# A change to a kernel

A Trainium2 kernel in raw Bass. Each change is traced through the code before it is run; then its result is given, and at the end why.

## The inputs

From the reference program:

~~~python
D_MODEL = 1024
BATCH = 1
SEQ = 512
DEPTH = 2
SSM_WIDTH = D_MODEL // 4
MLSTM_WIDTH = D_MODEL // 4
NSA_WIDTH = D_MODEL // 2
D_MIX = SSM_WIDTH + MLSTM_WIDTH + NSA_WIDTH
SSM_GROUP = 16
SSM_GROUPS = SSM_WIDTH // SSM_GROUP
SSM_STATE = 64
DT_MIN = 1e-3
DT_MAX = 1e-1
MLSTM_HEADS = 4
MLSTM_HEAD_DIM = MLSTM_WIDTH // MLSTM_HEADS
MLSTM_CHUNK = 128
MLSTM_CONV = 4
NSA_HEAD_DIM = 64
NSA_HEADS = NSA_WIDTH // NSA_HEAD_DIM
NSA_KV_GROUPS = 2
NSA_KV_WIDTH = NSA_KV_GROUPS * NSA_HEAD_DIM
CMP_BLOCK = 32
CMP_STRIDE = 16
CMP_HIDDEN = 256
SEL_BLOCK = 64
SEL_TOPN = 8
WINDOW = 256
Q_BLOCK = 128
FORCE_SCORE = 1e4
NEG_INF = -1e30
ROPE_THETA = 500000.0
ROPE_DIMS = NSA_HEAD_DIM // 4
D_FF = 4 * D_MODEL
EPS = 1e-6
D_IN = SSM_WIDTH + 4 * MLSTM_WIDTH + 2 * MLSTM_HEADS + NSA_WIDTH + 6 * NSA_KV_WIDTH + 3 * NSA_HEADS
kernel_name = 'hybrid_s5_mlstm_nsa_sandwich'
F32 = jnp.float32
~~~

The reference program's inputs, by name, type and shape:

~~~text
x: float32 [1, 512, 1024]
positions: int32 [1, 512]
ln_mix_pre: float32 [2, 1024]
ln_mix_post: float32 [2, 1024]
ln_mlp_pre: float32 [2, 1024]
ln_mlp_post: float32 [2, 1024]
w_in: float32 [2, 1024, 2592]
w_out: float32 [2, 1024, 1024]
ssm_lambda_re: float32 [2, 16, 64]
ssm_lambda_im: float32 [2, 16, 64]
ssm_b_re: float32 [2, 16, 64, 16]
ssm_b_im: float32 [2, 16, 64, 16]
ssm_c_re: float32 [2, 16, 16, 64]
ssm_c_im: float32 [2, 16, 16, 64]
ssm_d: float32 [2, 256]
ssm_log_dt: float32 [2, 16]
ssm_w_glu: float32 [2, 256, 256]
mlstm_conv: float32 [2, 4, 512]
mlstm_b_i: float32 [2, 4]
mlstm_b_f: float32 [2, 4]
cmp_pe_k: float32 [2, 32, 64]
cmp_w1_k: float32 [2, 2048, 256]
cmp_w2_k: float32 [2, 256, 64]
cmp_pe_v: float32 [2, 32, 64]
cmp_w1_v: float32 [2, 2048, 256]
cmp_w2_v: float32 [2, 256, 64]
gn_ssm: float32 [2, 256]
gn_mlstm: float32 [2, 256]
gn_nsa: float32 [2, 512]
mlp_w1: float32 [2, 1024, 4096]
mlp_w2: float32 [2, 4096, 1024]
~~~

## The kernel

This version passes the check below. Parts that the changes do not touch are left out, as marked.

~~~python
from contextlib import ExitStack
import concourse.bass as bass
from concourse import mybir
F32 = mybir.dt.float32
F32R = mybir.dt.float32r
I32 = mybir.dt.int32
ALU = mybir.AluOpType
ACT = mybir.ActivationFunctionType
AX = mybir.AxisListType.X
P = 128
DEPTH, D, T = 2, 1024, 512
NT = T // P
KD = D // P
SSM, MLS, NSA = D // 4, D // 4, D // 2
# ... lines 15 to 17 left out
MH, HD, KCONV = 4, 64, 4
NH, NGR = NSA // HD, 2
R = NH // NGR
CB, CS_, CHID = 32, 16, 256
NCMP = T // CS_ - CB // CS_ + 1
# ... lines 23 to 30 left out
ZV, ZO, ZI, ZFG, ZQ = 0, MLS, 2 * MLS, 2 * MLS + MH, 2 * MLS + 2 * MH
ZKC = ZQ + NSA
GW = NGR * HD
ZVC, ZKS, ZVS, ZKW, ZVW = (ZKC + n * GW for n in range(1, 6))
ZG = ZKC + 6 * GW
R_PRE, R_MLP, R_GN, R_D, R_CONV = 0, 8, 16, 24, 26
# ... lines 37 to 40 left out
NROW = R_DT + NJ
# ... lines 42 to 52 left out
COMPRESSED, SELECTED, WINDOW = range(3)
# ... lines 54 to 91 left out
def build(nc, t, out):
    ctx = ExitStack()
    with ctx:
        at = [nc.sbuf_base]
        place = {}
        def over(name, shape, under, dt=F32):
            return nc.alloc_sbuf_tensor_at(name, shape, dt, offset=place[under])
        def sb(name, shape, dt=F32):
            place[name] = at[0]
            size = 4
            for n in shape[1:]:
                size *= n
            size = (size + 31) // 32 * 32
            tensor = nc.alloc_sbuf_tensor_at(name, shape, dt, offset=at[0])
            at[0] += size
            return tensor
# ... lines 108 to 118 left out
        mask = sb("mask", [P, 512])
        wmask = sb("wmask", [P, 384])
        cmask = sb("cmask", [P, NT, 32])
# ... lines 122 to 131 left out
        sel2 = sb("sel2", [MH, 2, P])
        keep = sb("keep", [MH, T])
# ... lines 134 to 141 left out
        pcol = sb("pcol", [P, NROW])
        dt8 = sb("dt8", [NROW, 2])
        gateb = sb("gateb", [MH, 2])
        wglu = sb("wglu", [P, 2, SSM])
        w2c = sb("w2c", [P, 2, 2, HD])
# ... lines 147 to 152 left out
        su = sb("su", [P, 2, T])
        qkr = sb("qkr", [P, 4, KCONV - 1 + T])
        ytok = over("ytok", [P, NT, MLS + NSA], "fbuf")
        work = at[0]
        vr = sb("vr", [P, NJ, T])
        vi = over("vi", [P, NJ, T], "fbuf")
# ... lines 159 to 162 left out
        bTl = over("bTl", [P, 4, P], "bd", F32R)
        place["behind gpost"] = place["gpost"] + 2 * T * 4
        suh = over("suh", [P, 2, T], "gpost", F32R)
        sul = over("sul", [P, 2, T], "behind gpost", F32R)
        cb = sb("cb", [P, 2, 2, P])
        cT = sb("cT", [P, 2, 2, P])
        tmp = sb("tmp", [P, 4, T])
        s5_end = at[0]
        at[0] = work
        tang = sb("tang", [P, NJ, L + 1])
        tnum = sb("tnum", [P, NJ, L + 1])
        assert at[0] <= work + NJ * T * 4
        tred = over("tred", [P, NJ, L + 1], "fbuf")
# ... lines 176 to 181 stand in the diff
        so = sb("so", [P, NT, MLS])
        rows = over("rows", [MH, 8, T], "xl")
        msr = sb("msr", [MH, NT])
        colt = sb("colt", [P, 4, NT, MH])
        cst = sb("cst", [P, 2, HD + 1])
        dec = sb("dec", [P, 2, NT])
        mden = sb("mden", [P, 2, NT, MH])
        mtmp = sb("mtmp", [P, MH, HD + 1])
        mls_end = at[0]
        at[0] = work
        qa = over("qa", [P, NT, R, NGR, HD], "xh")
        flat = over("flat", [P, 2, CB // 2, NGR, NCMP], "wl")
        qh = sb("qh", [P, R, T], F32R)
# ... lines 195 to 201 stand in the diff
        place["behind ytok"] = place["fbuf"] + NT * (MLS + NSA) * 4
        hg = over("hg", [P, 4, NGR * NCMP], "behind ytok")
        place["behind rtmp"] = place["behind qa"] + 4 * NT * NH * ROT * 4
        gate = over("gate", [P, NT, 3 * NH], "behind rtmp")
        am = sb("am", [P, 4, 12])
        cf = sb("cf", [P, 2, 12])
        diag = over("diag", [P, 2, 3, R, P], "xl", F32R)
        place["behind diag"] = place["xl"] + 2 * 3 * R * P * 4
        kch = over("kch", [P, NGR, P], "behind diag", F32R)
        place["behind kch"] = place["behind diag"] + NGR * P * 4
        kcl = over("kcl", [P, NGR, P], "behind kch", F32R)
        pT = over("pT", [P, 4, R, P], "xh")
        prod = sb("prod", [P, 2, R, 3, HD])
        junkz = over("junkz", [P, 512], "z")
        gsq = over("gsq", [P, NT, MLS + NSA], "z")
# ... lines 217 to 219 left out
        fh = sb("fh", [P, FF // 2 // P, T], F32R)
        fl = sb("fl", [P, FF // 2 // P, T], F32R)
        act_t = sb("act_t", [P, 2, T])
        sq_t = sb("sq_t", [P, 2, T])
        mlp_end = at[0]
        ps = [ctx.enter_context(nc.psum_tensor(f"ps{n}", [P, 512], F32)) for n in range(8)]
# ... lines 226 to 228 left out
            assert numbers == list(range(numbers[0], numbers[0] + len(numbers)))
            return made, range(numbers[0], numbers[0] + len(numbers))
        once, _ = sems("x_landed pool_made rope_ready rope_trig setup_steps stored")
        s, layer_sems = sems("""
            rows_landed params_landed raw_landed0 raw_landed1 raw_landed2 raw_landed3 raw_landed4 raw_landed5
            w_hi w_lo w_used whole_used evacuated f_sum f_gain
# ... lines 235 to 242 stand in the diff
            g_sq g_ms g_rt g_y""")
        raw_landed = [s[f"raw_landed{n}"] for n in range(NRAW)]
        def chain(engine, semaphore):
            count = [0]
            def link(instruction):
                count[0] += 1
                instruction.then_inc(semaphore, 1)
                engine.wait_ge(semaphore, count[0])
            return link
        wmaskT_f = over("wmaskT_f", [P, 3, P], "z")
        cmaskT_f = over("cmaskT_f", [P, NT, P], "su")
        with nc.Block() as block:
# ... lines 255 to 261 left out
            def _(pool):
                link = chain(pool, once["pool_made"])
# ... lines 264 to 266 left out
                for tile, value in ((ident, 0.0), (mask, 0.0), (wmask, 0.0), (cmask, 0.0), (cvalid, 1.0), (nident, 0.0),
# ... lines 268 to 275 left out
                keep_where(mask[:, 384:512], [[-1, P]], 0, 1, NEG)
                keep_where(wmask[:, 256:384], [[-1, P]], 0, 1, NEG)
                keep_where(wmask[:, 0:128], [[1, P]], -1, -1, NEG)
                keep_where(cmask[:], [[P, NT], [-CS_, 32]], 1 - CB, 1, NEG)
# ... lines 280 to 284 left out
                keep_where(cmaskT_f[:], [[0, NT], [0, P]], NCMP - 1, -1, NEG)
# ... lines 286 to 319 left out
        with nc.Fori(0, DEPTH) as layer:
            with nc.Block() as block:
# ... lines 322 to 343 left out
                in_banks = [4, 2, 4, 4, 4, 4]
# ... lines 345 to 360 left out
                N_VA = 4 + 1 + 2 * NT + 2
                @block.sync
                def _(sp):
                    def load(tile, src, slow=False, landed="params_landed"):
                        params.append(sp.dma_start(tile, src, allow_slow_non_contiguous=slow).then_inc(s[landed], 16))
                    def load_unit(n):
                        src, kind, width = units[n]
# ... lines 368 to 373 left out
                    for row, src in (
                        (R_PRE, t["ln_mix_pre"][layer].rearrange("(k p) -> k p", p=P)),
                        (R_MLP, t["ln_mlp_pre"][layer].rearrange("(k p) -> k p", p=P)),
                        (R_GN, t["gn_ssm"][layer].rearrange("(k p) -> k p", p=P)),
                        (R_GN + 2, t["gn_mlstm"][layer].rearrange("(k p) -> k p", p=P)),
                        (R_GN + 4, t["gn_nsa"][layer].rearrange("(k p) -> k p", p=P)),
                        (R_D, t["ssm_d"][layer].rearrange("(k p) -> k p", p=P)),
                        (R_CONV, t["mlstm_conv"][layer].rearrange("k (c p) -> (k c) p", p=P)),
# ... lines 382 to 397 left out
                    load(w2c[:, 0], t["cmp_w2_k"][layer].rearrange("(c p) n -> p c n", p=P))
                    load(w2c[:, 1], t["cmp_w2_v"][layer].rearrange("(c p) n -> p c n", p=P))
# ... lines 400 to 409 left out
                def _(pool):
                    def split_low(k):
                        pool.wait_ge(s["w_hi"], k + 1)
                        n = splits[k]
                        width = units[n][2]
                        pool.tensor_tensor(wl[:, k % NSPLIT, 0:width], unit_tile(n), wh[:, k % NSPLIT, 0:width].bitcast(F32),
                                           ALU.subtract).then_inc(s["w_lo"], 1)
                    pool.memset(qkr[:, :, 0:KCONV - 1], 0.0).then_inc(s["m_pad"], 1)
# ... lines 418 to 423 stand in the diff
                    for i in range(NT):
# ... lines 425 to 441 stand in the diff
                        if v >= 2:
                            pool.wait_ge(s["n_shifted"], att_end[v - 2])
                        for kind in (COMPRESSED, WINDOW):
                            shift = am[:, v % 4].rearrange("p (r k) -> p k r", k=3)[:, kind].unsqueeze(2)
                            pool.tensor_tensor(diag[:, slot, kind], nident[:].unsqueeze(1).to_broadcast([P, R, P]),
                                               shift.to_broadcast([P, R, P]), ALU.mult).then_inc(s["n_diag_rest"], 1)
                    def summed(v):
                        i, g = tile_of[v], v % NGR
                        to = ytok[:, i, MLS + g * R * HD:MLS + (g + 1) * R * HD].rearrange("p (r d) -> p r d", r=R)
                        pool.wait_ge(s["n_o"], v + 1)
                        pool.tensor_tensor(to, prod[:, v % 2, :, 0], prod[:, v % 2, :, 1], ALU.add).then_inc(s["n_y"], 1)
                        pool.wait_ge(s["n_y"], 2 * v + 1)
                        pool.tensor_tensor(to, to, prod[:, v % 2, :, 2], ALU.add).then_inc(s["n_y"], 1)
# ... lines 455 to 472 left out
                def _(act):
                    link = chain(act, s["act_steps"])
                    def split_high(k):
                        n = splits[k]
                        width = units[n][2]
# ... lines 478 to 480 left out
                        act.activation(wh[:, k % NSPLIT, 0:width], unit_tile(n), ACT.Copy).then_inc(s["w_hi"], 1)
# ... lines 482 to 498 left out
                    def square(src, into, squares=junk):
                        if squared[0]:
                            act.wait_ge(s["ssq"], squared[0])
                        act.activation(squares[:, 0:src.shape[-1]], src, ACT.Square, accum_out=into).then_inc(s["ssq"], 1)
# ... lines 503 to 512 left out
                    def turned_high(first, gains, count0):
                        for k in range(KD):
                            act.wait_ge(s["turned"], first + k + 1)
                            act.activation(xh[:, k], ps[k][:], ACT.Identity, scale=pcol[:, gains + k:gains + k + 1]).then_inc(
                                s["x_hi"], 1)
                    def take_in(b):
                        for n in range(in_banks[b]):
                            if n < in_banks[b] - 1:
                                act.wait_ge(s["bank_done"], sum(in_banks[:b]) - b + n + 1)
                            else:
                                product_done(act, b)
                            if b == 0 and n < 2:
                                act.activation(su[:, n], ps[n][:], ACT.Copy)
                                last = act.activation(suh[:, n], ps[n][:], ACT.Copy)
                            elif b < 2:
                                last = act.activation(qkr[:, 2 * b + n % 2, KCONV - 1:], ps[n][:], ACT.Copy)
# ... lines 529 to 531 left out
                            last.then_inc(s["bank_out"], 1)
# ... lines 533 to 537 left out
                    def s5_dt():
                        act.activation(small[:, S_DT], pcol[:, R_DT:R_DT + NJ], ACT.Exp).then_inc(s["s5_dt"], 1)
                    def s5_trig():
                        act.wait_ge(s["s5_ang"], 1)
                        act.activation(small[:, S_MAG], small[:, S_X], ACT.Exp)
# ... lines 543 to 556 left out
                    for n in range(2):
                        act.wait_ge(s["s5_ypre"], n + 1)
                        act.activation(tmp[:, 2 + n], tmp[:, n], ACT.Gelu_apprx_tanh).then_inc(s["s5_gelu"], 1)
                    for n in range(2):
                        act.wait_ge(s["s5_glu"], n + 1)
                        act.activation(tmp[:, n], ps[6 + n][:], ACT.Sigmoid).then_inc(s["s5_sig"], 1)
# ... lines 563 to 573 stand in the diff
                    act.wait_ge(s["m_rows"], 1)
                    act.activation(rows[:, 5:8], rows[:, 5:8], ACT.Exp).then_inc(s["m_exp"], 1)
# ... lines 576 to 601 stand in the diff
                    last.then_inc(s["n_kch"], 1)
                    def head_squares(v):
                        act.wait_ge(s["n_y"], 2 * (v + 1))
                        act.activation(gsq[:, tile_of[v]], ytok[:, tile_of[v]], ACT.Square).then_inc(s["g_sq"], 1)
                    for k in range(N_IN, N_IN + NSPLIT - 1):
                        split_high(k)
                    for n in range(len(att)):
# ... lines 609 to 611 left out
                        act.activation(pT[:, n % 4], ps[2 + n % 4][:].rearrange("p (r q) -> p r q", r=R), ACT.Exp,
# ... lines 613 to 618 left out
                    for k in range(2):
                        act.activation(xh[:, k], su[:, k], ACT.Copy).then_inc(s["x_hi"], 1)
                    for k in range(2, KD):
                        act.wait_ge(s["turned"], KD + k - 1)
                        act.activation(xh[:, k], ps[k][:], ACT.Identity, scale=pcol[:, R_GN + k:R_GN + k + 1]).then_inc(
# ... lines 624 to 672 left out
                def _(dve):
# ... lines 674 to 677 left out
                    def root_mean(n):
# ... lines 679 to 681 left out
                        dve.tensor_scalar(stat[:, 1, :], stat[:, 0, :], 1.0 / D, EPS, ALU.mult, ALU.add).then_inc(s["msq"], 1)
# ... lines 683 to 693 left out
                    def post_norm(n, which):
                        root_mean(n)
                        for i in range(NT):
                            if which:
                                dve.wait_ge(s["f_gain"], NT + i + 1)
                            dve.scalar_tensor_tensor(h[:, i], fbuf[:, i], stat[:, 1, i:i + 1], h[:, i], ALU.mult,
                                                     ALU.add).then_inc(s["h_new"], 1)
# ... lines 701 to 704 left out
                    dve.tensor_copy(prow[R_DT:R_DT + NJ, :].rearrange("j (g p) -> j g p", g=2),
                                    dt8[R_DT:R_DT + NJ, :].unsqueeze(2).to_broadcast([NJ, 2, NP_])).then_inc(s["cols_turned"], 1)
                    dve.wait_ge(s["cols_turned"], 2)
                    dve.tensor_copy(pcol[:], ps[7][:, 0:NROW]).then_inc(s["cols_ready"], 1)
# ... lines 709 to 766 left out
                    dve.wait_ge(s["bank_out"], 2)
# ... lines 768 to 777 left out
                    for j in range(NJ):
# ... lines 779 to 784 left out
                        tt(by_chunk(tmp[:, 3]), re_, sin_, ALU.mult).then_inc(s["s5_rot"], 1)
# ... lines 786 to 789 left out
                    for c in range(NT):
# ... lines 791 to 797 left out
                        if c < NT - 1:
# ... lines 799 to 804 left out
                            link(tt(sm_(S_IIM), sm_(S_T2), sm_(S_T3), ALU.add))
                    for j in range(NJ):
                        cos_, sin_ = cos_sin(j)
                        re_, im_ = by_chunk(vr[:, j]), by_chunk(vi[:, j])
                        tt(by_chunk(tmp[:, 0]), re_, cos_, ALU.mult)
                        tt(by_chunk(tmp[:, 1]), im_, sin_, ALU.mult)
                        tt(by_chunk(tmp[:, 2]), im_, cos_, ALU.mult)
                        link(tt(by_chunk(tmp[:, 3]), re_, sin_, ALU.mult))
                        link(tt(vr[:, j], tmp[:, 0], tmp[:, 1], ALU.subtract))
                        tt(vi[:, j], tmp[:, 2], tmp[:, 3], ALU.add).then_inc(s["s5_x"], 1)
                        dve.wait_ge(s["s5_x"], j + 1)
                    dve.wait_ge(s["s5_x"], NJ)
                    def rope(x, heads):
                        shape = [P, NT, heads, ROT]
                        size = NT * heads * ROT
                        ts = [rtmp[:, n, 0:size].rearrange("p (i a c) -> p i a c", i=NT, a=heads) for n in range(4)]
                        cos_, sin_ = (v[:].unsqueeze(2).to_broadcast(shape) for v in (cosr, sinr))
                        x1, x2 = x[:, :, :, 0:ROT], x[:, :, :, ROT:2 * ROT]
                        tt(ts[0], x1, cos_, ALU.mult)
                        tt(ts[1], x2, sin_, ALU.mult)
                        tt(ts[2], x2, cos_, ALU.mult)
                        link(tt(ts[3], x1, sin_, ALU.mult))
                        tt(x1, ts[0], ts[1], ALU.subtract)
                        return tt(x2, ts[2], ts[3], ALU.add)
                    dve.wait_ge(s["bank_out"], sum(in_banks))
                    rope(z[:, :, ZKC:ZKC + GW].rearrange("p i (a d) -> p i a d", d=HD), NGR).then_inc(s["n_rope"], 1)
                    dve.wait_ge(s["n_rope"], 1)
                    for n in range(2):
                        dve.wait_ge(s["s5_y"], n + 1)
                        dve.scalar_tensor_tensor(tmp[:, n], su[:, n], pcol[:, R_D + n:R_D + n + 1], ps[4 + n][:], ALU.mult,
                                                 ALU.add).then_inc(s["s5_ypre"], 1)
                    for kv, pe_row in ((0, R_PEK), (1, R_PEV)):
                        dve.wait_ge(s["n_kT"], 1 + kv)
                        for g in range(NGR):
                            src = ps[2 + kv][g * HD:(g + 1) * HD, :].rearrange("p (m q) -> p q m", q=CS_)
                            for q in range(2):
                                to = slice(q * HD, (q + 1) * HD)
                                for half in range(2):
                                    js = slice(half * 8, half * 8 + 8)
                                    last = tt(flat[to, kv, js, g, :], src[:, q::2, half:half + NCMP],
                                              pcol[to, pe_row + half * 8:pe_row + half * 8 + 8].unsqueeze(2).to_broadcast(
                                                  [HD, 8, NCMP]), ALU.add)
                        last.then_inc(s["n_flat"], 1)
                    for n in range(2):
# ... lines 849 to 879 stand in the diff
                    link(dve.tensor_tensor_scan(rows[:, 3], rows[:, 1], rows[:, 0], 0.0, ALU.add, ALU.max))
                    tt(rows[:, 4], rows[:, 2], rows[:, 3], ALU.subtract)
                    tt(rows[:, 0], rows[:, 0], rows[:, 2], ALU.subtract)
                    dve.memset(msr[:, 0:1], 0.0)
                    link(dve.tensor_copy(msr[:, 1:NT], rows[:, 3, L - 1:T - 1:L]))
                    crow = [MH, NT, L]
                    tt(by_chunk(rows[:, 5]), by_chunk(rows[:, 4]), msr[:].unsqueeze(2).to_broadcast(crow), ALU.add)
# ... lines 887 to 897 stand in the diff
                            span = slice(c * L, (c + 1) * L)
                            last = dve.scalar_tensor_tensor(wT[:, head, span], ps[4 + head][:, span],
                                                            colt[:, 0, c, head:head + 1], maskT[:], ALU.add, ALU.add)
                        last.then_inc(s["m_arg"], 1)
                    for n in range(2):
                        dve.wait_ge(s["m_kT"], n + 1)
                        tt(kw[:, :, 2 * n:2 * n + 2], ps[n][:].rearrange("p (c a d) -> p c a d", c=NT, a=2),
                           colt[:, 2, :, 2 * n:2 * n + 2].unsqueeze(3).to_broadcast([P, NT, 2, HD]), ALU.mult).then_inc(s["m_kw"], 1)
                    for head in range(MH):
                        dve.wait_ge(s["m_s"], head + 1)
# ... lines 908 to 913 stand in the diff
                        if c == 0:
                            dve.tensor_copy(cst[:], ps[2][:, 0:2 * W1].rearrange("p (a d) -> p a d", a=2)).then_inc(s["m_state"], 1)
                            dve.tensor_copy(nu[:, 0], ps[0][:, 0:MH * W1].rearrange("p (n d) -> p n d", n=MH)).then_inc(s["m_nu"], 1)
                            continue
                        if c < NT - 1:
                            dve.wait_ge(s["m_state"], 2 * c - 1)
                            for a in range(2):
                                dve.scalar_tensor_tensor(cst[:, a], cst[:, a], dec[:, a, c:c + 1], ps[2][:, a * W1:(a + 1) * W1],
                                                         ALU.mult, ALU.add).then_inc(s["m_state"], 1)
                        for odd in range(2):
                            link(tt(mtmp[:, odd::2], ps[1 + 2 * odd][:, 0:2 * W1].rearrange("p (n d) -> p n d", n=2),
                                    colt[:, 1, c, odd::2].unsqueeze(2).to_broadcast([P, 2, W1]), ALU.mult))
                        tt(nu[:, c], mtmp[:], ps[0][:, 0:MH * W1].rearrange("p (n d) -> p n d", n=MH), ALU.add).then_inc(
# ... lines 927 to 930 left out
                    link(dve.reciprocal(mden[:, 1], mden[:, 0]))
                    dve.wait_ge(s["m_so"], 1)
                    for i in range(NT):
                        yt = ytok[:, i, 0:MLS].rearrange("p (n d) -> p n d", n=MH)
                        link(tt(yt, nu[:, i, :, 0:HD], mden[:, 1, i].unsqueeze(2).to_broadcast([P, MH, HD]), ALU.mult))
                    for i in range(NT):
                        last = tt(ytok[:, i, 0:MLS], ytok[:, i, 0:MLS], so[:, i], ALU.mult)
                    last.then_inc(s["m_out"], 1)
# ... lines 939 to 944 stand in the diff
                            rows_ = slice(g * HD, (g + 1) * HD)
                            last = tt(ksl[rows_, n, g], ps[5 + n][rows_, :], ksh[rows_, n, g].bitcast(F32), ALU.subtract)
                        last.then_inc(s["n_k"], 1)
                    dve.wait_ge(s["n_kch"], 1)
# ... lines 949 to 969 stand in the diff
                        last.then_inc(s["n_max"], 1)
                    def diagonals(v):
                        slot = v % 2
                        if v >= 2:
                            dve.wait_ge(s["n_shifted"], att_end[v - 2])
                        dve.wait_ge(s["n_max"], R * (v + 1))
                        shift = am[:, v % 4].rearrange("p (r k) -> p k r", k=3)[:, SELECTED].unsqueeze(2)
                        tt(diag[:, slot, SELECTED], nident[:].unsqueeze(1).to_broadcast([P, R, P]),
                           shift.to_broadcast([P, R, P]), ALU.mult).then_inc(s["n_diag"], 1)
                    def gated(v):
# ... lines 980 to 984 left out
                        for n in range(2):
                            last = dve.reciprocal(cf[:, slot, 6 * n:6 * n + 6], o[n][:, :, HD])
                        link(last)
                        link(tt(cf[:, slot], cf[:, slot], gate[:, i, 3 * R * g:3 * R * (g + 1)], ALU.mult))
                        if i == 0:
                            for r in range(R):
                                one = cf[:, slot, 3 * r + COMPRESSED:3 * r + COMPRESSED + 1]
                                last = tt(one, one, cvalid[:], ALU.mult)
                            link(last)
                        for n in range(2):
                            last = tt(prod[:, slot, 2 * n:2 * n + 2].rearrange("p r k d -> p (r k) d"), o[n][:, :, 0:HD],
                                      cf[:, slot, 6 * n:6 * n + 6].unsqueeze(2).to_broadcast([P, 6, HD]), ALU.mult)
# ... lines 997 to 1007 left out
                    heads = MH + NH
                    for n, i in enumerate(tile_of[::NGR]):
                        dve.wait_ge(s["g_sq"], n + 1)
                        last = dve.tensor_reduce(gst[:, 2, i], gsq[:, i].rearrange("p (n d) -> p n d", d=HD), AX, ALU.add)
                    link(last)
                    dve.tensor_scalar(gst[:, 0], gst[:, 2], 1.0 / HD, EPS, ALU.mult, ALU.add).then_inc(s["g_ms"], 1)
                    dve.wait_ge(s["g_rt"], 1)
                    link(dve.reciprocal(gst[:, 2], gst[:, 1]))
                    for i in tile_of[::NGR]:
                        yt = ytok[:, i].rearrange("p (n d) -> p n d", d=HD)
                        tt(yt, yt, gst[:, 2, i].unsqueeze(2).to_broadcast([P, heads, HD]), ALU.mult).then_inc(s["g_y"], 1)
                    for k in range(2):
                        dve.wait_ge(s["x_hi"], KD + k + 1)
                        tt(xl[:, k], su[:, k], xh[:, k].bitcast(F32), ALU.subtract).then_inc(s["x_lo"], 1)
# ... lines 1022 to 1048 left out
                    for half in range(2):
                        b = B_DOWN[1] + half
                        dve.wait_ge(s["w_used"], blocks[b][0] + blocks[b][1])
                        for i in range(NT):
                            into = fbuf[:, i, 512 * half:512 * half + 512]
                            tt(into, into, ps[4 * (b % 2) + i][:], ALU.add).then_inc(s["f_sum"], 1)
                    post_norm(3, 1)
                @block.tensor
                def _(pe):
                    def product(b, inputs=None, between=()):
                        first, deep, on_features, width = blocks[b]
                        group = 4 * (b % 2) if b >= B_OUT else 0
                        between = dict(between)
                        def bank_free(k, n):
                            if 0 < b < B_OUT and k == 0:
                                pe.wait_ge(s["bank_out"], sum(in_banks[:b - 1]) + min(n, in_banks[b - 1] - 1) + 1)
# ... lines 1065 to 1150 left out
                    pe.wait_ge(s["bank_out"], sum(in_banks))
# ... lines 1152 to 1154 left out
                    last.then_inc(s["m_gateT"], 1)
# ... lines 1156 to 1159 left out
                    pe.wait_ge(s["n_rope"], 1)
                    keys_turned(2, ZKC)
                    keys_turned(3, ZVC)
                    pe.wait_ge(s["s5_gelu"], 2)
                    for m in range(2):
                        for c in range(2):
                            last = pe.matmul(ps[6 + m][:], wglu[:, c, m * P:(m + 1) * P], tmp[:, 2 + c], start=c == 0, stop=c == 1)
                        last.then_inc(s["s5_glu"], 1)
                    for m in range(2):
                        pe.wait_ge(s["s5_sq"], m + 1)
                        pe.matmul(ps[4 + m][:], bones[:], tmp[:, m], start=True, stop=True).then_inc(s["s5_ms"], 1)
                    pe.wait_ge(s["s5_sig"], 2)
# ... lines 1172 to 1184 left out
                    pe.wait_ge(s["m_exp"], 1)
                    for a, row in enumerate((0, 5, 6, 7)):
                        for c in range(NT):
                            col = (a * NT + c) * MH
                            pe.transpose(ps[2][:, col:col + MH], rows[:, row, c * L:(c + 1) * L], ident[0:MH, 0:MH])
                    for a in range(2):
                        last = pe.matmul(ps[3][:, a * NT:(a + 1) * NT], sel2[:, a], rows[:, 5, L - 1:T:L], start=True, stop=True)
                    last.then_inc(s["m_colT"], 1)
                    pe.wait_ge(s["s5_rt"], 2)
                    pe.wait_ge(s["n_hid"], 4)
                    for head in range(MH):
                        pe.matmul(ps[4 + head][:], sel[:, head], rows[:, 4], start=True, stop=True).then_inc(s["m_bc"], 1)
                    pe.wait_ge(s["m_qk"], 4)
                    for n in range(2):
                        for c in range(NT):
                            last = pe.transpose(ps[n][:, c * L:(c + 1) * L], qk[:, 2 + n, c * L:(c + 1) * L], ident[:])
                        last.then_inc(s["m_kT"], 1)
                    for head in range(MH):
                        pe.wait_ge(s["m_arg"], head + 1)
                        rows_ = slice(HD * (head % 2), HD * (head % 2) + HD)
                        for c in range(NT):
                            span = slice(c * L, (c + 1) * L)
                            last = pe.matmul(ps[4 + head][:, span], qk[rows_, 2 + head // 2, span], qk[rows_, head // 2, span],
                                             start=True, stop=True)
                        last.then_inc(s["m_s"], 1)
                    W1 = HD + 1
                    pe.wait_ge(s["m_kw"], 2)
                    pe.wait_ge(s["m_va"], 1 + NT)
                    pe.wait_ge(s["m_cols"], 1)
                    for c in range(NT):
                        span = slice(c * L, (c + 1) * L)
# ... lines 1216 to 1218 left out
                        for head in range(MH):
                            if c == 0:
                                pe.wait_ge(s["m_p"], head + 1)
                            rows_ = slice(HD * (head % 2), HD * (head % 2) + HD)
                            cols = slice(head * W1, (head + 1) * W1)
                            last = pe.matmul(ps[0][:, cols], wT[:, head, span], va[:, c, head], start=True, stop=True)
                            if c:
                                cols = slice(head // 2 * W1, (head // 2 + 1) * W1)
                                last = pe.matmul(ps[1 + 2 * (head % 2)][:, cols], qk[rows_, head // 2, span],
                                                 cst[rows_, head // 2], start=True, stop=True)
                            if c < NT - 1:
                                a = head // 2
                                last = pe.matmul(ps[2][rows_, a * W1:(a + 1) * W1], kw[:, c, head], va[:, c, head], start=True,
                                                 stop=True)
# ... lines 1233 to 1238 stand in the diff
                                pe.wait_ge(s["n_qa"], i + 1)
                            last = pe.transpose(ps[r][:, i * P:(i + 1) * P], qa[:, i, r].rearrange("p g d -> p (g d)"), ident[:])
# ... lines 1241 to 1266 stand in the diff
                        i, g, slot = tile_of[v], v % NGR, v % 2
                        cols = slice(tile * P, (tile + 1) * P)
                        if kind == SELECTED:
                            pe.wait_ge(s["n_diag"], v + 1)
                        else:
                            pe.wait_ge(s["n_diag_rest"], 2 * v + (1 if kind == COMPRESSED else 2))
                        if n >= 4:
                            pe.wait_ge(s["n_exp"], n - 3)
                        bank = ps[2 + n % 4][:].rearrange("p (r q) -> p r q", r=R)
                        if kind == COMPRESSED:
                            kh, kl = kch[:, g], kcl[:, g]
                        else:
                            kh, kl = (x[:, kind - SELECTED, g, cols] for x in (ksh, ksl))
                        q_high, q_low = (x[:, :, i * P:(i + 1) * P] for x in (qh, ql))
                        pe.matmul(bank, kh, q_high, start=True, stop=False)
                        pe.matmul(bank, kh, q_low, start=False, stop=False)
                        pe.matmul(bank, kl, q_high, start=False, stop=False)
                        msk = None
                        if kind == COMPRESSED:
# ... lines 1286 to 1288 left out
                        elif kind == WINDOW and tile == i - WIN // P:
                            msk = wmaskT[:, 0]
                        if msk is not None:
                            pe.matmul(bank, identr[:], msk.unsqueeze(1).to_broadcast([P, R, P]), start=False, stop=False)
                        pe.matmul(bank, onesr[:], diag[:, slot, kind], start=False, stop=True).then_inc(
                            s["n_shifted"], 1)
                    def values(n):
# ... lines 1296 to 1302 left out
                        val = vca[:, g] if kind == COMPRESSED else vsw[:, kind - SELECTED, tile, g]
# ... lines 1304 to 1309 left out
                    pe.wait_ge(s["n_va"], N_VA)
# ... lines 1311 to 1359 left out
~~~

## The check

Each version is built for the chip and then run in the instruction-level simulator with its race detector on. The run must end, and the outputs must be finite and agree with the reference within bounds. A version can fail by a data race, a semaphore race, a deadlock, NaN or inf, wrong values, a read of memory that it has not written, or a refusal by the build. The simulator fills memory that was never written with NaN and refuses most reads of bytes that still belong to an earlier tile.

## Change 1, to the kernel above

~~~diff
--- before.py
+++ after.py
@@ -176,6 +176,7 @@
         at[0] = work
         qk = sb("qk", [P, 4, T])
         wT = sb("wT", [P, MH, T])
+        ctmp = over("ctmp", [P, T], "wT")
         kw = sb("kw", [P, NT, MH, HD])
         va = sb("va", [P, NT, MH, HD + 1])
         nu = sb("nu", [P, NT, MH, HD + 1])
@@ -195,7 +196,8 @@
         ql = sb("ql", [P, R, T], F32R)
         ksh = over("ksh", [P, 2, NGR, T], "qkr", F32R)
         ksl = sb("ksl", [P, 2, NGR, T], F32R)
-        vsw = sb("vsw", [P, 2, NT, NGR, HD + 1])
+        place["behind mlstm"] = mls_end
+        vsw = over("vsw", [P, 2, NT, NGR, HD + 1], "behind mlstm")
         vca = sb("vca", [P, NGR, HD + 1])
         place["behind qa"] = place["xh"] + NT * NSA * 4
         rtmp = over("rtmp", [P, 4, NT * NH * ROT], "behind qa")
@@ -235,8 +237,8 @@
             act_steps dve_steps cols_turned cols_ready ssq msq rms normed turned x_hi x_lo h_new
             f_relu f_sq f_hi f_lo
             gains_landed bank_done bank_out s5_dt s5_ang s5_trig s5_phase s5_table s5_nat s5_natT s5_mats s5_bu s5_rot s5_x s5_y
-            s5_ypre s5_gelu s5_glu s5_sig s5_sq s5_ms s5_rt
-            m_pad m_conv m_qk m_gateT m_fx m_ln m_rows m_exp m_colT m_bc m_cols m_arg m_w m_s m_p m_kT m_kw
+            s5_ypre s5_gelu s5_glu s5_sig s5_sq s5_ms s5_rt s5_done
+            m_pad conv_steps m_conv m_conv_k m_qk m_gateT m_fx m_ln m_rows m_exp m_colT m_bc m_cols m_arg m_w m_s m_p m_kT m_kw
             m_va n_va m_chunk m_state m_nu m_so m_out
             n_rope n_qa n_qT n_q n_ql n_kT n_kh n_k n_flat n_hid n_kcT n_kch n_kc n_gate
             n_score n_max n_diag n_diag_rest n_shifted n_exp n_av n_o n_y
@@ -418,6 +420,18 @@
                     for k in range(N_IN):
                         split_low(k)
                     pool.wait_ge(s["s5_ypre"], 2)
+                    conv_link = chain(pool, s["conv_steps"])
+                    for n in range(2, 4):
+                        for k in range(KCONV):
+                            tap = pcol[:, R_CONV + 4 * k + n:R_CONV + 4 * k + n + 1].to_broadcast([P, T])
+                            into = ctmp[:] if k else qk[:, n]
+                            conv_link(pool.tensor_tensor(into, qkr[:, n, k:k + T], tap, ALU.mult))
+                            if k:
+                                last = pool.tensor_tensor(qk[:, n], qk[:, n], ctmp[:], ALU.add)
+                                if k < KCONV - 1:
+                                    conv_link(last)
+                        last.then_inc(s["m_conv_k"], 1)
+                        pool.wait_ge(s["m_conv_k"], n - 1)
                     pool.wait_ge(s["bank_out"], sum(in_banks))
                     pool.memset(va[:], 1.0).then_inc(s["m_va"], 1)
                     pool.wait_ge(s["m_va"], 1)
@@ -425,17 +439,20 @@
                         pool.tensor_copy(va[:, i, :, 0:HD], z[:, i, ZV:ZV + MLS].rearrange("p (h d) -> p h d", h=MH)).then_inc(
                             s["m_va"], 1)
                     pool_link = chain(pool, s["n_va"])
-                    pool.wait_ge(s["n_rope"], 2)
-                    pool.wait_ge(s["m_out"], 1)
-                    for keys in (ksh, ksl, kch, kcl):
-                        pool_link(pool.memset(keys[:].bitcast(F32), 0.0))
+                    pool.wait_ge(s["m_conv"], 2)
+                    pool_link(pool.memset(ksh[:].bitcast(F32), 0.0))
+                    pool.wait_ge(s["s5_done"], 2)
                     pool_link(pool.memset(vsw[:], 1.0))
                     for n, a in enumerate((ZVS, ZVW)):
                         for i in range(NT):
                             pool_link(pool.tensor_copy(vsw[:, n, i, :, 0:HD],
                                                        z[:, i, a:a + GW].rearrange("p (g d) -> p g d", g=NGR)))
+                    pool.wait_ge(s["m_out"], 1)
+                    for keys in (kch, kcl):
+                        pool_link(pool.memset(keys[:].bitcast(F32), 0.0))
                     pool_link(pool.memset(vca[:], 0.0))
                     pool_link(pool.memset(vca[0:NCMP, :, HD:HD + 1], 1.0))
+                    pool_link(pool.memset(ksl[:].bitcast(F32), 0.0))
                     def diagonals(v):
                         slot = v % 2
                         pool.wait_ge(s["n_max"], R * (v + 1))
@@ -563,11 +580,6 @@
                     for n in range(2):
                         act.wait_ge(s["s5_ms"], n + 1)
                         act.activation(tmp[:, n], ps[4 + n][:], ACT.Sqrt, bias=consts[:, 1:2]).then_inc(s["s5_rt"], 1)
-                    for n in range(4):
-                        act.wait_ge(s["m_conv"], n + 1)
-                        act.activation(qk[:, n], qk[:, n], ACT.Silu).then_inc(s["m_qk"], 1)
-                    act.activation(so[:], z[:, :, ZO:ZO + MLS], ACT.Sigmoid).then_inc(s["m_so"], 1)
-                    act.activation(gate[:], z[:, :, ZG:ZG + 3 * NH], ACT.Sigmoid).then_inc(s["n_gate"], 1)
                     act.wait_ge(s["m_fx"], 1)
                     link(act.activation(rows[:, 6], rows[:, 6], ACT.Exp, scale=-1.0))
                     act.activation(rows[:, 6], rows[:, 6], ACT.Ln, bias=1.0).then_inc(s["m_ln"], 1)
@@ -576,26 +588,32 @@
                     for n in range(4):
                         act.wait_ge(s["whole_used"], len(wholes))
                         act.activation(hg[:, n], ps[6][:, n * NGR * NCMP:(n + 1) * NGR * NCMP], ACT.Gelu_apprx_tanh).then_inc(s["n_hid"], 1)
+                    for n in range(4):
+                        act.wait_ge(s["m_conv" if n < 2 else "m_conv_k"], n % 2 + 1)
+                        act.activation(qk[:, n], qk[:, n], ACT.Silu).then_inc(s["m_qk"], 1)
+                    act.wait_ge(s["s5_done"], 2)
+                    act.activation(so[:], z[:, :, ZO:ZO + MLS], ACT.Sigmoid).then_inc(s["m_so"], 1)
+                    act.activation(gate[:], z[:, :, ZG:ZG + 3 * NH], ACT.Sigmoid).then_inc(s["n_gate"], 1)
+                    for head in range(MH):
+                        act.wait_ge(s["m_arg"], head + 1)
+                        act.activation(wT[:, head], wT[:, head], ACT.Exp).then_inc(s["m_w"], 1)
                     act.wait_ge(s["n_rope"], 2)
                     for i in range(NT):
                         act.activation(qa[:, i].rearrange("p r g d -> p g r d"),
                                        z[:, i, ZQ:ZQ + NSA].rearrange("p (g r d) -> p g r d", g=NGR, r=R),
                                        ACT.Copy).then_inc(s["n_qa"], 1)
-                    for head in range(MH):
-                        act.wait_ge(s["m_arg"], head + 1)
-                        act.activation(wT[:, head], wT[:, head], ACT.Exp).then_inc(s["m_w"], 1)
                     for r in range(R):
                         act.wait_ge(s["n_qT"], r + 1)
                         act.activation(qh[:, r], ps[r][:], ACT.Copy).then_inc(s["n_q"], 1)
                     for n in range(2):
                         act.wait_ge(s["n_kT"], n + 3)
-                        act.wait_ge(s["n_va"], 4)
+                        act.wait_ge(s["n_va"], 1)
                         for g in range(NGR):
                             rows_ = slice(g * HD, (g + 1) * HD)
                             last = act.activation(ksh[rows_, n, g], ps[5 + n][rows_, :], ACT.Copy)
                         last.then_inc(s["n_kh"], 1)
                     act.wait_ge(s["n_kcT"], 1)
-                    act.wait_ge(s["n_va"], N_VA)
+                    act.wait_ge(s["n_va"], N_VA - 1)
                     for g in range(NGR):
                         rows_ = slice(g * HD, (g + 1) * HD)
                         last = act.activation(kch[rows_, g, 0:NCMP], ps[7][rows_, 0:NCMP], ACT.Copy)
@@ -849,31 +867,15 @@
                         dve.wait_ge(s["s5_sig"], n + 1)
                         link(tt(su[:, n], tmp[:, 2 + n], tmp[:, n], ALU.mult))
                         tt(tmp[:, n], su[:, n], su[:, n], ALU.mult).then_inc(s["s5_sq"], 1)
-                    for n in range(2):
-                        dve.wait_ge(s["s5_rt"], n + 1)
-                        link(dve.reciprocal(tmp[:, 2 + n], tmp[:, n]))
-                        link(dve.scalar_tensor_tensor(su[:, n], su[:, n], pcol[:, R_GN + n:R_GN + n + 1], tmp[:, 2 + n],
-                                                      ALU.mult, ALU.mult))
-                    dve.wait_ge(s["m_pad"], 1)
-                    for n in range(4):
-                        tap = lambda k: pcol[:, R_CONV + 4 * k + n:R_CONV + 4 * k + n + 1]
-                        link(dve.tensor_scalar(qk[:, n], qkr[:, n, 0:T], tap(0), None, ALU.mult))
-                        for k in range(1, KCONV):
-                            last = dve.scalar_tensor_tensor(qk[:, n], qkr[:, n, k:k + T], tap(k), qk[:, n], ALU.mult, ALU.add)
-                            if k < KCONV - 1:
-                                link(last)
-                        last.then_inc(s["m_conv"], 1)
                     dve.wait_ge(s["m_gateT"], 1)
                     link(dve.tensor_scalar(rows[:, 0], ps[0][0:MH, :], gateb[:, 0:1], None, ALU.add))
                     link(dve.tensor_scalar(rows[:, 5], ps[1][0:MH, :], gateb[:, 1:2], None, ALU.add))
                     absolute(dve, rows[:, 6], rows[:, 5]).then_inc(s["m_fx"], 1)
-                    dve.wait_ge(s["bank_out"], sum(in_banks))
-                    link(rope(z[:, :, ZQ:ZQ + NSA].rearrange("p i (a d) -> p i a d", d=HD), NH))
-                    for a in (ZKS, ZKW):
-                        last = rope(z[:, :, a:a + GW].rearrange("p i (a d) -> p i a d", d=HD), NGR)
-                        if a != ZKW:
-                            link(last)
-                    last.then_inc(s["n_rope"], 1)
+                    for n in range(2):
+                        dve.wait_ge(s["s5_rt"], n + 1)
+                        link(dve.reciprocal(tmp[:, 2 + n], tmp[:, n]))
+                        dve.scalar_tensor_tensor(su[:, n], su[:, n], pcol[:, R_GN + n:R_GN + n + 1], tmp[:, 2 + n], ALU.mult,
+                                                 ALU.mult).then_inc(s["s5_done"], 1)
                     dve.wait_ge(s["m_ln"], 1)
                     link(dve.scalar_tensor_tensor(rows[:, 1], rows[:, 5], 0.0, rows[:, 6], ALU.min, ALU.subtract))
                     dve.tensor_tensor_scan(rows[:, 2], keep[:], rows[:, 1], 0.0, ALU.mult, ALU.add)
@@ -887,11 +889,21 @@
                     tt(by_chunk(rows[:, 6]), by_chunk(rows[:, 0]),
                        by_chunk(rows[:, 4])[:, :, L - 1:L].to_broadcast(crow), ALU.add)
                     dve.tensor_scalar(rows[:, 7], rows[:, 3], -1.0, None, ALU.mult).then_inc(s["m_rows"], 1)
+                    dve.wait_ge(s["m_pad"], 1)
+                    for n in range(2):
+                        tap = lambda k: pcol[:, R_CONV + 4 * k + n:R_CONV + 4 * k + n + 1]
+                        link(dve.tensor_scalar(qk[:, n], qkr[:, n, 0:T], tap(0), None, ALU.mult))
+                        for k in range(1, KCONV):
+                            last = dve.scalar_tensor_tensor(qk[:, n], qkr[:, n, k:k + T], tap(k), qk[:, n], ALU.mult, ALU.add)
+                            if k < KCONV - 1:
+                                link(last)
+                        last.then_inc(s["m_conv"], 1)
                     dve.wait_ge(s["m_colT"], 1)
                     dve.tensor_copy(dec[:], ps[3][:, 0:2 * NT].rearrange("p (a c) -> p a c", a=2))
                     link(dve.tensor_copy(colt[:], ps[2][:, 0:4 * NT * MH].rearrange("p (a c n) -> p a c n", a=4, c=NT)))
                     dve.tensor_scalar(colt[:, 2], colt[:, 2], HD ** -0.5, None, ALU.mult).then_inc(s["m_cols"], 1)
                     dve.wait_ge(s["m_cols"], 1)
+                    dve.wait_ge(s["m_conv_k"], 2)
                     for head in range(MH):
                         dve.wait_ge(s["m_bc"], head + 1)
                         for c in range(NT):
@@ -908,6 +920,13 @@
                         dve.wait_ge(s["m_w"], head + 1)
                         dve.scalar_tensor_tensor(wT[:, head], ps[4 + head][:], HD ** -0.5, wT[:, head], ALU.mult,
                                                  ALU.mult).then_inc(s["m_p"], 1)
+                    dve.wait_ge(s["bank_out"], sum(in_banks))
+                    link(rope(z[:, :, ZQ:ZQ + NSA].rearrange("p i (a d) -> p i a d", d=HD), NH))
+                    for a in (ZKS, ZKW):
+                        last = rope(z[:, :, a:a + GW].rearrange("p i (a d) -> p i a d", d=HD), NGR)
+                        if a != ZKW:
+                            link(last)
+                    last.then_inc(s["n_rope"], 1)
                     W1 = HD + 1
                     for c in range(NT):
                         dve.wait_ge(s["m_chunk"], c + 1)
@@ -939,6 +958,7 @@
                     for r in range(R):
                         dve.wait_ge(s["n_q"], r + 1)
                         tt(ql[:, r], ps[r][:], qh[:, r].bitcast(F32), ALU.subtract).then_inc(s["n_ql"], 1)
+                    dve.wait_ge(s["n_va"], N_VA)
                     for n in range(2):
                         dve.wait_ge(s["n_kh"], n + 1)
                         for g in range(NGR):
@@ -949,21 +969,22 @@
                     for g in range(NGR):
                         rows_ = slice(g * HD, (g + 1) * HD)
                         tt(kcl[rows_, g, 0:NCMP], ps[7][rows_, 0:NCMP], kch[rows_, g, 0:NCMP].bitcast(F32), ALU.subtract)
-                    dve.tensor_copy(vca[0:NCMP, :, 0:HD], ps[2][0:NCMP, 0:GW].rearrange(
+                    dve.tensor_copy(vca[0:NCMP, :, 0:HD], ps[4][0:NCMP, 0:GW].rearrange(
                         "p (g d) -> p g d", g=NGR)).then_inc(s["n_kc"], 1)
                     dve.wait_ge(s["n_gate"], 1)
                     def maxima(v, r):
                         i, slot = tile_of[v], v % 4
                         width = (i + 1) * P
+                        bank = 0 if v else 2 * r
                         if v >= 4 and r == 0:
                             dve.wait_ge(s["n_diag_rest"], 2 * (v - 3))
                             dve.wait_ge(s["n_diag"], v - 3)
                         n_win = min(i + 1, WIN // P + 1)
                         dve.wait_ge(s["n_score"], R * v + r + 1)
                         for kind, scores_, msk in (
-                            (COMPRESSED, ps[1][:, 384:384 + NCMP], cmask[:, i, 0:NCMP]),
-                            (WINDOW, ps[1][:, 0:n_win * P], wmask[:, 384 - n_win * P:384]),
-                            (SELECTED, ps[0][:, 0:width], mask[:, 512 - width:512]),
+                            (COMPRESSED, ps[bank + 1][:, 384:384 + NCMP], cmask[:, i, 0:NCMP]),
+                            (WINDOW, ps[bank + 1][:, 0:n_win * P], wmask[:, 384 - n_win * P:384]),
+                            (SELECTED, ps[bank][:, 0:width], mask[:, 512 - width:512]),
                         ):
                             last = dve.tensor_tensor_reduce(scores_, scores_, msk, 1.0, 3 * NEG,
                                                             ALU.add, ALU.max, am[:, slot, 3 * r + kind:3 * r + kind + 1])
@@ -1233,6 +1254,14 @@
                         last.then_inc(s["m_chunk"], 1)
                     pe.wait_ge(s["n_rope"], 2)
                     pe.wait_ge(s["m_nu"], NT)
+                    for g in range(NGR):
+                        blocks_ = slice(g * NCMP, (g + 1) * NCMP)
+                        for c in range(2):
+                            pe.matmul(ps[7][g * HD:(g + 1) * HD, 0:NCMP], w2c[:, 0, c], hg[:, c, blocks_], start=c == 0, stop=c == 1)
+                        for c in range(2):
+                            last = pe.matmul(ps[4][0:NCMP, g * HD:(g + 1) * HD], hg[:, 2 + c, blocks_], w2c[:, 1, c],
+                                             start=c == 0, stop=c == 1)
+                    last.then_inc(s["n_kcT"], 1)
                     for r in range(R):
                         for i in range(NT):
                             if r == 0:
@@ -1241,26 +1270,19 @@
                         last.then_inc(s["n_qT"], 1)
                     keys_turned(5, ZKS)
                     keys_turned(6, ZKW)
+                    pe.wait_ge(s["n_kc"], 1)
                     pe.wait_ge(s["n_k"], 2)
-                    for g in range(NGR):
-                        blocks_ = slice(g * NCMP, (g + 1) * NCMP)
-                        for c in range(2):
-                            pe.matmul(ps[7][g * HD:(g + 1) * HD, 0:NCMP], w2c[:, 0, c], hg[:, c, blocks_], start=c == 0, stop=c == 1)
-                        for c in range(2):
-                            last = pe.matmul(ps[2][0:NCMP, g * HD:(g + 1) * HD], hg[:, 2 + c, blocks_], w2c[:, 1, c],
-                                             start=c == 0, stop=c == 1)
-                    last.then_inc(s["n_kcT"], 1)
-                    pe.wait_ge(s["n_kc"], 1)
                     def scores(v, r):
                         i, g = tile_of[v], v % NGR
                         n_win = min(i + 1, WIN // P + 1)
-                        if v or r:
+                        bank = 0 if v else 2 * r
+                        if v:
                             pe.wait_ge(s["n_max"], R * v + r)
                         q = qh[:, r, i * P:(i + 1) * P]
-                        pe.matmul(ps[0][:, 0:(i + 1) * P], q, ksh[:, 0, g, 0:(i + 1) * P], start=True, stop=True)
-                        pe.matmul(ps[1][:, 0:n_win * P], q, ksh[:, 1, g, (i + 1 - n_win) * P:(i + 1) * P], start=True,
+                        pe.matmul(ps[bank][:, 0:(i + 1) * P], q, ksh[:, 0, g, 0:(i + 1) * P], start=True, stop=True)
+                        pe.matmul(ps[bank + 1][:, 0:n_win * P], q, ksh[:, 1, g, (i + 1 - n_win) * P:(i + 1) * P], start=True,
                                   stop=True)
-                        pe.matmul(ps[1][:, 384:384 + 32], q, kch[:, g, 0:32], start=True, stop=True).then_inc(
+                        pe.matmul(ps[bank + 1][:, 384:384 + 32], q, kch[:, g, 0:32], start=True, stop=True).then_inc(
                             s["n_score"], 1)
                     def shifted(n):
                         v, kind, tile = att[n]
~~~

### Trace

1. Hunks in order.
 - `ctmp` is laid over `wT`; `vsw` moves to `mls_end`.
 - Semaphores `s5_done`, `conv_steps`, `m_conv_k` are added.
 - GpSimd gains the convolution for n=2,3 and reorders its memsets on `n_va`.
 - ScalarE moves Silu, `so`, `gate` and the `wT` Exp, and changes two `n_va` waits.
 - VectorE moves the gate rows, the s5 finish, the convolution for n=0,1 and the rope, and gains waits on `m_conv_k` and `n_va`. The `vca` source becomes ps[4], and `maxima` uses `bank`.
 - TensorE moves the `n_kcT` products before the q transposes, and `scores` uses banks 2r and 2r+1 at v=0.

2. Does the GpSimd convolution read complete inputs? Its start is `pool.wait_ge(s["s5_ypre"], 2)`. VectorE passes `dve.wait_ge(s["bank_out"], sum(in_banks))` before either `s5_ypre` increment, so ScalarE has written qkr slots 2 and 3. pcol was written earlier on VectorE. The pad comes from GpSimd's own memset, with no direct wait on `m_pad`. Each later `split_low` completes with a `w_lo` increment, the input products consume those results, and their banks lead to `bank_out` and then `s5_ypre`. The Trainium skill's GPSIMD page says a core takes its next instruction only after its own share, and that completion needs all eight cores. The `w_lo` increment therefore implies that the memset is done, and the indirect path orders the pad.

3. Run the convolution. For n=2, k=0 links a write of qk[:,2] (`conv_steps` 1). k=1 links the ctmp product (2) and the add (3), k=2 gives 4 and 5, and the k=3 product gives 6. The last add raises `m_conv_k` to 1, and `pool.wait_ge(s["m_conv_k"], n - 1)` waits for 1. For n=3 the steps reach 12 and the wait is for 2. Each ctmp rewrite follows the completed add that read it. Operands are SBUF fp32, and a `[P,1]` broadcast as a source only repeats reads.

4. Who else owns qk and ctmp bytes? qk is work+0..8191, and ctmp is the first 2048 bytes from work+8192. Both lie inside vr, which has NJ=8 slots of 2048 bytes if the 1024 states fill 128 partitions. vr's last readers feed ps[4+n], and `s5_ypre` 2 follows `s5_y` 2. VectorE first writes wT after `dve.wait_ge(s["m_conv_k"], 2)`. ScalarE Silu for n=2,3 waits for `m_conv_k` 1 and 2. These uses are ordered.

5. Does `s5_done` replace the lost order? It is raised twice, after each final read of tmp[:,2+n]. ScalarE waits for 2 before `so`, and GpSimd before `vsw`. VectorE's own later msr memset comes after a linked instruction following `m_ln`; in-order completion on that queue covers the unlinked tmp read. The su reads at the end follow ScalarE's same wait.

6. Does vsw overlap something live? The mlstm part takes 8192+8192+4096+4160+4160+4096 = 32896 bytes, then 32+256+544+32+128+1056, so `mls_end` is work+34944. The printed attention part is qh, ql, ksl 24576, vca 544, am 192, cf 96, prod 6144: work+31552. Thus vsw at 34944..39103 clears both, as far as printed allocations show. Sources ZVS and ZVW are never roped, so dropping the `n_rope` wait exposes no read.

7. Count `n_va`. ksh gives 1, vsw 2, eight copies 10, kch and kcl 12, vca 13 and 14, ksl 15. `N_VA` = 4+1+8+2 = 15. ScalarE waits for 1 before ksh and 14 before kch; VectorE waits for 15 before ksl, which also covers vca. The ksh memset over qkr waits for `m_conv` 2 and follows GpSimd's own `m_conv_k` 2. kch, kcl, vca and ksl start after `m_out`, when rows, nu, so, kw and va have been consumed.

8. Is there a cycle? VectorE issues `m_fx`, `s5_done`, `m_rows`, then `m_conv` without needing the later Silu. ScalarE issues `s5_rt`, `m_ln`, `m_exp`, `n_hid`, then Silu. TensorE `m_colT` needs `m_exp`, and `m_bc` needs `n_hid` 4 and `s5_rt` 2; neither needs `m_qk`. VectorE `m_arg` feeds Exp, which now stands before the wait for `n_rope` 2. That move matters because rope is now after `m_p`, which needs `m_w`. `m_kT` needs `m_qk` 4, already issued ahead of Exp on ScalarE. GpSimd needs `s5_ypre`, `bank_out`, `m_conv`, `s5_done` and `m_out` in turn; `m_out` needs `m_so`, which waits on none of the later memsets. No printed wait closes a loop.

9. Are ps[4] and ps[7] free for the moved products? Their last contents are read by VectorE in the `m_p` instructions, and TensorE waited for all four before chunk 0. hg was complete at `n_hid` 4. q transposes use ps[0..3] after `m_nu` NT, keys use 5 and 6, so ps[4] stays intact until the vca copy. The products use disjoint quadrants in ps[7] and successive disjoint columns in ps[4], so no open group is cleared.

10. Scores at v=0 take pairs 0/1, 2/3, 4/5, 6/7 with no `n_max` wait. Before them TensorE has `n_kc` 1 and `n_k` 2, which on VectorE come after the ql reads, key subtractions, kcl and vca; ScalarE's reads of those banks precede `n_kh` and `n_kch`. All eight banks are drained. `maxima` reads the same pair after `n_score` r+1 while TensorE fills another pair, so banks do not collide. v=1, r=0 waits for `n_max` 4 and returns to 0/1; the last v waits for R*v+r likewise.

11. Could `shifted(0)` overwrite a v=0 score in ps[2..5]? Its final matmul needs diag, and the wait stands ahead of the first matmul: `n_diag` or `n_diag_rest`. Both builders wait for `n_max` R*(v+1) = 4, so all v=0 maxima are done. Value banks follow exponentials of those results.

12. Does moved rope disturb qa, gate or pT? rtmp spans xh+8192..12287, qa and pT stay below 8192, and gate begins at 12288. ScalarE copies z only after `n_rope` 2. Rope runs before the chunk loop, and its three calls are linked through their shared scratch.

13. No fault was met. The riskiest new access is GpSimd's use of ctmp inside wT, closed by `dve.wait_ge(s["m_conv_k"], 2)`. Next is v=0 scores in eight banks, closed by `n_kc`, `n_k` and `n_max`. Omitted allocation lines leave some doubt. A pass is forecast.

Verdict before the run: it passes the check (chance of passing: 86 in 100).

### Result

The version passed the check.

## Why change 1 passed

A near version failed with a data race:

~~~text
RaceCondition: Single-core race (core 0)
WRITE(wT_111) without proper synchronization with prior op READ(ctmp_112) which is Pool instruction #110, but this WRITE is only synchronized with Pool instructions through #96.
Prior Instruction I-1677 :  PL TensorTensor wait:S[conv_steps]>=12 out=[dt.float32@qk_110_set+1536:[[2048, 128], [1, 512]]] in=[dt.float32@qk_110_set+1536:[[2048, 128], [1, 512]], dt.float32@ctmp_112_set:[[512, 128], [1, 512]]] op=AluOpType.add  update:S[m_conv_k]++1
[cut]
~~~

From that version to this one:

~~~diff
--- before.py
+++ after.py
@@ -904,4 +904,5 @@
                     dve.tensor_scalar(colt[:, 2], colt[:, 2], HD ** -0.5, None, ALU.mult).then_inc(s["m_cols"], 1)
                     dve.wait_ge(s["m_cols"], 1)
+                    dve.wait_ge(s["m_conv_k"], 2)
                     for head in range(MH):
                         dve.wait_ge(s["m_bc"], head + 1)
~~~

`ctmp` is laid over the first 2048 bytes per partition of `wT`, which is exactly `wT[:, 0]`. GpSimd uses it as scratch for the convolution of the two key slots, n=2 and 3, while VectorE later writes `wT[:, head, span]` for head 0. The line between them is `dve.wait_ge(s["m_conv_k"], 2)`. The last add for n=3, which reads `ctmp`, raises `m_conv_k` to 2.

Nothing else orders that first write. `m_cols` is VectorE's own, and `m_bc` depends on `n_hid` and `s5_rt`. TensorE waits for `m_qk` 4, which does imply the convolution, only after issuing `m_bc`.

The near version lacks just that wait. Its message names the write of `wT_111` against the read of `ctmp_112` by an add carrying `wait:S[conv_steps]>=12` and `update:S[m_conv_k]++1`. That is the last add for n=3: `conv_link` counts six links per n, twice. VectorE was ordered with Pool only through instruction #96, not #110. The overlap and waits come from the code; the rule that unordered accesses to shared bytes fail comes from the message.

On a chip. No chip run of this version is shown, and a pass in the simulator leaves that open.

The trace in hindsight. The forecast was right. Step 4 decided it, naming the very wait whose removal gives the race; step 3's count of 12 matches the message. Step 9 is false in "TensorE waited for all four before chunk 0": the waits stand inside chunk 0, `if c == 0: pe.wait_ge(s["m_p"], head + 1)`, one per head. All four are still met before the moved products, so its conclusion holds. Steps 4 and 6 rested on left-out lines, for the last readers of `vr` and for other allocations. No step tested the `va` memset, which waits for `bank_out` but not `s5_done`, against `tmp`; the place of `tmp` depends on left-out lines. The pass settles both for the simulator.

To carry over. When work moves to another engine with scratch laid over a buffer, check that the buffer's first writer waits for the last reader of the scratch, by a semaphore that this reader itself raises or one that follows from it.
